# A change to a kernel

A Trainium2 kernel in Tile. Each change is traced through the code before it is run; then its result is given, and at the end why.

## The inputs

From the reference program:

~~~python
D_MODEL = 1024
BATCH = 1
SEQ = 256
DEPTH = 1
N_MEM = 256
HEAD_DIM = 64
FOX_HEADS = D_MODEL // HEAD_DIM
FOX_W = FOX_HEADS * HEAD_DIM
SB_HEADS = D_MODEL // HEAD_DIM
SB_W = SB_HEADS * HEAD_DIM
LRU_W = D_MODEL
LRU_BLOCKS = D_MODEL // HEAD_DIM
LRU_BW = LRU_W // LRU_BLOCKS
LRU_CONV = 4
LRU_C = 8.0
MEM_HEADS = 4
MEM_HD = D_MODEL // MEM_HEADS
MEM_W = MEM_HEADS * MEM_HD
N_BRANCH = 4
BRANCH_W = D_MODEL
D_FF = ((8 * D_MODEL // 3 + 255) // 256) * 256
FFN_CONV = 3
Q_BLOCK = 128
EPS = 1e-6
N_IN = 3 * FOX_W + FOX_HEADS + 2 * LRU_W + 3 * SB_W + MEM_W + N_BRANCH * D_MODEL
DEPTH_2 = 2
GRID_W = 64
CTX_LEN = 256
N_HEADS = 8
N_KV_HEADS = 2
HEAD_DIM_2 = 128
Q_PER_KV = N_HEADS // N_KV_HEADS
ROPE_THETA = 10000.0
GLA_HEADS = 4
GLA_DK = D_MODEL // 2 // GLA_HEADS
GLA_DV = D_MODEL // GLA_HEADS
GLA_RANK = 16
GLA_TAU = 16.0
GLA_CHUNK = 64
CONV_CH = D_MODEL
CONV_WIDTH = 31
D_FF_2 = -(-8 * D_MODEL // (3 * 256)) * 256
ALPHA = (2.0 * DEPTH_2) ** 0.25
def setup_inputs(seed=0):
    out = dict(first_inputs(seed))
    for name, value in second_inputs(seed + 1).items():
        if name != "x":
            out[name + "_2"] = value
    return out
def setup_inputs(seed=0):
    import zlib
    import numpy as np
    out = dict(_drawn_inputs(seed))
    spreads = {}
    factors = {'attn_norm_g': 6.676,
     'mem_norm_g': 8.0,
     'fox_q_norm_g': 8.0,
     'fox_k_norm_g': 8.0,
     'lru_conv_b': 5.65,
     'lru_b_a': 8.0,
     'lru_b_x': 8.0,
     'mem_q_norm_g': 8.0,
     'mem_k_norm_g': 8.0,
     'b_gate': 8.0,
     'ffn_norm_g': 4.93,
     'ffn_conv_b': 8.0,
     'ctx_2': 8.0,
     'c_ctx_2': 8.0,
     'b_ada_2': 6.706,
     'q_norm_2': 8.0,
     'k_norm_2': 8.0,
     'w_att_o_2': 7.4,
     'gla_w_a2_2': 8.0,
     'gla_b_a_2': 8.0,
     'gla_norm_2': 8.0,
     'conv_b_dw_2': 8.0,
     'conv_ln_g_2': 8.0,
     'conv_ln_b_2': 8.0}
    for name, (base, spread) in spreads.items():
        noise = np.random.default_rng([zlib.crc32(name.encode()), seed]).standard_normal(out[name].shape)
        drawn = base * np.exp(spread * noise) if base else spread * noise
        out[name] = jnp.asarray(drawn.astype(out[name].dtype))
    for name, factor in factors.items():
        out[name] = (out[name] * factor).astype(out[name].dtype)
    return out
~~~

## The kernel

This version passes the check below. Parts that the changes do not touch are left out, as marked.

~~~python
import math
from contextlib import ExitStack, contextmanager
from itertools import chain
import numpy as np
import concourse.bass as bass
import concourse.tile as tile
from concourse import mybir
F32 = mybir.dt.float32
F32R = mybir.dt.float32r
I32 = mybir.dt.int32
U8 = mybir.dt.uint8
AF = mybir.ActivationFunctionType
ALU = mybir.AluOpType
AX = mybir.AxisListType
P = 128
D = 1024
T = 256
KT = 8
FT = 22
EPS = 1e-6
ALPHA = 4.0 ** 0.25
# ... lines 22 to 24 left out
for _n, _w in (("foxq", D), ("foxk", D), ("foxv", D), ("foxf", 16), ("lrux", D), ("lrug", D),
               ("sbq", D), ("sbk", D), ("sbv", D), ("memq", D), ("gates", 4 * D)):
    C1[_n] = (_o, _o + _w)
    _o += _w
C2 = {}
_o = 0
for _n, _w in (("k", 256), ("v", 256), ("kg", 512), ("vg", D), ("glr", 32), ("q", D), ("qg", 512),
# ... lines 32 to 39 stand in the diff
         ("foxq", "F", 8), ("foxk", "F", 8), ("foxv", "V", 8),
         ("sbq", "F", 8), ("sbk", "F", 8), ("sbv", "V", 8), ("memq", "F", 8)]
    p += [(f"gb{n}", "F", 16) for n in range(4)]
    p += [("out", "F", 8), ("gu", "F", 2 * FT), ("dn", "D", 24)]
    for l in range(2):
# ... lines 45 to 51 stand in the diff
        o += n
    return pos, o
POS, NUNITS = _plan()
PV = {}
_o = 0
for _n, _w in (("attn_g", 8), ("mem_g", 8), ("bf", 1), ("fqg", 2), ("fkg", 2), ("lcw", 32), ("lcb", 8), ("lba", 8),
               ("lbx", 8), ("lam", 8), ("mqg", 2), ("mkg", 2), ("bgate", 32), ("ffn_g", 8), ("fcw", 66), ("fcb", 22),
               *[(f"{n}{l}", w) for l in range(2) for n, w in (
                   ("qn", 1), ("kn", 1), ("gn", 2), ("dw", 248), ("dwb", 8), ("clg", 8), ("clb", 8),
                   ("l1g", 8), ("l1b", 8), ("l2g", 8), ("l2b", 8), ("bada", 48))],
               ("c", 16)):
    PV[_n] = (_o, _o + _w)
    _o += _w
# ... lines 65 to 71 stand in the diff
CB = {}
_o = 0
for _n, _w in (("b64", P), ("nT", P), ("nones", P), ("cmask", T), ("smask", P), ("samask", P)):
    CB[_n] = (_o, _o + _w)
    _o += _w
NCB = _o
def _consts():
    c = np.zeros((P, NCC), np.float32)
    c1 = np.zeros((P, NCB), np.float32)
    i = np.arange(P)
    def put(n, v):
        d, t = (c, CC) if n in CC else (c1, CB)
        d[:, t[n][0]:t[n][1]] = v
    put("ident", np.eye(P))
# ... lines 86 to 92 stand in the diff
    put("smask", (i[:, None] < i[None]).astype(np.float32))
    put("samask", np.where(i[:, None] < i[None], 0.0, -BIG))
    t = np.arange(T)
    inv = 10000.0 ** (-np.arange(0, 64, 2, dtype=np.float32) / np.float32(64))
    inv = inv.astype(np.float32)
    ang = np.concatenate([(t // 64).astype(np.float32)[:, None] * inv, (t % 64).astype(np.float32)[:, None] * inv], -1)
    co, si = np.cos(ang).T, np.sin(ang).T
    put("cosx", np.concatenate([co, co], 0))
    put("sinx", np.concatenate([-si, si], 0))
    g = np.zeros((P, len(LEVELS), P), np.float32)
    for n, s in enumerate(LEVELS):
# ... lines 104 to 108 left out
def _pack(x):
    ws = np.zeros((NUNITS, P, 1024), np.float32)
    def f(m):
        return m.reshape(KT, P, m.shape[1] // P, P).transpose(2, 1, 0, 3)
    def putf(name, m):
        u = f(m)
        ws[POS[name]:POS[name] + len(u)] = u.reshape(len(u), P, 1024)
    def putpair(name, a, b):
        u = np.stack([f(a), f(b)], 1)
        u = u.reshape(-1, P, 1024)
        ws[POS[name]:POS[name] + len(u)] = u
    def putv(name, m):
# ... lines 121 to 137 stand in the diff
    putv("memv", wk[:, D:])
    for n in ("lrux", "lrug", "foxq", "foxk", "sbq", "sbk", "memq"):
        putf(n, w[:, slice(*C1[n])])
    for n in ("foxv", "sbv"):
        putv(n, w[:, slice(*C1[n])])
    g = w[:, slice(*C1["gates"])]
    for n in range(4):
        putpair(f"gb{n}", g[:, n * D:(n + 1) * D], x["w_branch"][0, n])
# ... lines 146 to 152 stand in the diff
        def col(n):
            return w[:, slice(*C2[n])]
        def per_head(m):
            return m.reshape(D, -1, P)[:, :, order].reshape(D, -1)
# ... lines 157 to 161 left out
        putv(f"vg{l}", col("vg"))
        gl = np.zeros((D, P), np.float32)
# ... lines 164 to 166 left out
        glu = col("glu")
        putpair(f"glu{l}", glu[:, D:], glu[:, :D])
        ga = col("gates")
        for n, o in enumerate(("w_att_o_2", "w_gla_o_2", "w_conv_o_2")):
# ... lines 171 to 177 stand in the diff
        v = v.reshape(-1, P).T
        a, b = PV[n]
        pv[:, a:a + v.shape[1]] = v
    vec("attn_g", x["attn_norm_g"][0])
    vec("mem_g", x["mem_norm_g"][0])
    pv[:16, PV["bf"][0]] = x["b_forget"][0]
    for n, k in (("fqg", "fox_q_norm_g"), ("fkg", "fox_k_norm_g")):
        pv[:64, PV[n][0]] = x[k][0]
        pv[64:, PV[n][0] + 1] = x[k][0]
# ... lines 187 to 210 left out
    cc = np.stack([x["c_2"][0].reshape(KT, P), x["c_ctx_2"].reshape(KT, P)], -1)
    pv[:, PV["c"][0]:PV["c"][1]] = cc.transpose(1, 0, 2).reshape(P, 16)
    wl = np.zeros((P, 2, KT, P), np.float32)
# ... lines 214 to 217 left out
    wff = x["w_in"][0][:, slice(*C1["foxf"])].reshape(KT, P, 16).transpose(1, 0, 2)
# ... lines 219 to 225 left out
    tok = np.stack([fm(x["x"][0]), fm(x["mem"][0]), fm(x["ctx_2"][0])])
# ... lines 227 to 231 left out
def run(*gens):
    for g in gens:
        for _ in g:
            pass
def step(g, n):
    for _ in range(n):
        if next(g, g) is g:
            return False
    return True
def weave(*parts):
    live = list(parts)
    while live:
        live = [(g, n) for g, n in live if step(g, n)]
# ... lines 245 to 255 left out
class Builder:
    AHEAD = 2
    def __init__(self, tc, a, ctx, order=None):
        self.tc, self.nc, self.a, self.ctx = tc, tc.nc, a, ctx
        self.n_lo = 0
        self.lo_pool = (3, 5)
        self.order, self.asked, self.ready = order, [], []
        self.n_ready = 0
# ... lines 264 to 269 stand in the diff
        self.stp = ep(name="stp", bufs=1, space=bass.MemoryType.PSUM)
    def act(self, out, in_, f=AF.Copy, **k):
        return self.nc.scalar.activation(out, in_, f, **k)
    def tt(self, out, a, b, op, eng=None):
        return (eng or self.nc.vector).tensor_tensor(out=out, in0=a, in1=b, op=op)
    def stt(self, out, a, s, b, op0, op1):
        return self.nc.vector.scalar_tensor_tensor(out=out, in0=a, scalar=s, in1=b, op0=op0, op1=op1)
# ... lines 277 to 279 left out
    def mm(self, out, l, r, start=True, stop=True, **k):
# ... lines 281 to 290 left out
    def cst(self, n):
        if n in CC:
            return self.cc[:, slice(*CC[n])]
        return self.cb[:, slice(*CB[n])]
    @contextmanager
    def pool(self, name, side=None):
        kw = {} if side is None else {"side": side}
        with self.tc.tile_pool(name=name, bufs=1, reuse_waits="tile", **kw) as p:
            yield p
    @contextmanager
    def phase(self, name, t1=6, t2=6, t4=0):
        old = getattr(self, "tmp", None)
        with self.pool(name) as p:
            self.tmp = (p, {"t1": t1, "t2": t2, "t4": t4})
            yield p
        self.tmp = old
    def t(self, name, w=T, rows=P):
        p, bufs = self.tmp
        tag = "t1" if w <= T else "t2" if w <= 512 else "t4"
        return p.tile([rows, w], F32, tag=tag, name=name, bufs=bufs[tag])
# ... lines 311 to 316 left out
    def split(self, src, hi, lo, eng=None):
        self.act(hi, src)
        self.tt(lo, src, hi.bitcast(F32), ALU.subtract, eng or self.lo_eng())
# ... lines 320 to 322 left out
    def unit(self, idx, n=1024):
        if self.order is None:
            self.asked.append((idx, n))
            return Null(), Null()
        assert self.order[len(self.asked)] == (idx, n)
        self.asked.append((idx, n))
        while self.n_ready < min(len(self.asked) + self.AHEAD, len(self.order)):
            self.ready.append(self.load(*self.order[self.n_ready]))
            self.n_ready += 1
        return self.ready.pop(0)
    def load(self, idx, n):
        raw = self.wp.tile([P, 1024], F32, tag="raw", name="raw", bufs=3)
# ... lines 335 to 340 left out
    def mm3(self, o, w, x, nk, xk, first=True, last=True):
        hi, lo = w
        xh, xl = x
        c = lambda t, k: t[:, k * P:(k + 1) * P]
        for k in range(nk):
            self.mm(o, c(hi, k), xh(xk + k), start=first and k == 0, stop=False)
        for k in range(nk):
            self.mm(o, c(hi, k), xl(xk + k), start=False, stop=False)
        for k in range(nk):
            self.mm(o, c(lo, k), xh(xk + k), start=False, stop=last and k == nk - 1)
    def pair(self, name, i, h, n=2):
        hh, hl = h
        ps = self.mmp.tile([P, 512], F32, tag="mm", name="mm")
# ... lines 354 to 357 left out
    def proj_pair(self, name, ft, ha, hb, N):
        out = []
        ps = None
        for j, (hh, hl) in enumerate((ha, hb)):
            if N == 512 or j == 0:
                ps = self.mmp.tile([P, 512], F32, tag="mm", name="mm")
            o = ps[:, :N] if N == 512 else ps[:, j * N:(j + 1) * N]
            w = self.unit(POS[name] + 2 * ft + j)
            self.mm3(o, w, (lambda k, hh=hh: hh[:, k], lambda k, hl=hl: hl[:, k]), KT, 0)
            out.append(o)
        return out
    def tok(self, name, c, h):
        hh, hl = h
        w = [self.unit(POS[name] + 2 * c + j) for j in range(2)]
        ps = self.mmp.tile([P, 512], F32, tag="mm", name="mm")
        for t in range(2):
            n = 0
            for x, part in ((hh, 0), (hl, 0), (hh, 1)):
                for k in range(KT):
                    wk = w[k // 4][part][:, (k % 4) * T:(k % 4 + 1) * T]
                    self.mm(ps[:, t * T:(t + 1) * T], x[:, k, t * P:(t + 1) * P], wk, start=n == 0, stop=n == 23)
                    n += 1
        return ps.rearrange("p (t c) -> p t c", t=2)
    def rsqrt(self, ps, w, n):
        v, r, t = self.t("nv", w), self.t("nr", w), self.t("nt", w)
        self.ts(v, ps, 1.0 / n, EPS, ALU.mult, ALU.add)
        self.ts(r.bitcast(I32), v.bitcast(I32), -0.5, float(0x5F377000), ALU.mult, ALU.add)
        for c in (1.5009, 1.5000006):
            self.tt(t, r, r, ALU.mult)
            self.stt(t, t, -0.5, v, ALU.mult, ALU.mult)
# ... lines 388 to 394 stand in the diff
        ps = self.st()[:, :T]
        self.mm(ps, self.ones(), s)
        return ps
    def total_sq(self, x):
        ps = self.st()[:, :T]
        for f in range(0, KT, 4):
# ... lines 401 to 403 left out
            self.tt(a, a, b, ALU.add)
            for j in range(2):
                self.mm(ps, self.ones(), a[:, j * T:(j + 1) * T], start=f + j == 0, stop=f + j == 5)
        return ps
    def rms_h(self, x, g, hh, hl):
        r = self.rsqrt(self.total_sq(x), T, D)
        for f in range(KT):
            t = self.t("ht")
            self.stt(t, x[:, f], self.pvc(g, f), r, ALU.mult, ALU.mult)
            self.split(t, hh[:, f], hl[:, f])
# ... lines 414 to 417 left out
    def modulate(self, x, xc, sc, sh, hh, hl):
        r = self.ln_core(x, xc)
        for f in range(KT):
            t = self.t("ht")
            self.stt(t, xc[:, f], sc[:, f:f + 1], r, ALU.mult, ALU.mult)
            self.act(hh[:, f], t, AF.Identity, bias=sh[:, f:f + 1])
            self.stt(hl[:, f], t, sh[:, f:f + 1], hh[:, f].bitcast(F32), ALU.add, ALU.subtract)
    def post(self, z, g, b):
        r = self.ln_core(z, z)
        for f in range(KT):
            t = self.t("ht")
            self.stt(t, z[:, f], self.pvc(g, f), r, ALU.mult, ALU.mult)
            self.act(z[:, f], t, AF.Identity, bias=self.pvc(b, f))
    def attend(self, q, segs, vt, nd, evac):
        nk = len(segs) * T
        nkt = nk // P
        prs = []
        for qt in range(2):
# ... lines 436 to 444 left out
            self.ts(pr[:, :nk], pr[:, :nk], rs, None, ALU.mult)
            prs.append(pr)
        pts = []
        for i in range(0, nkt, 2):
            ps = self.ps("pt")
            for kt in range(i, i + 2):
                for qt in range(2):
                    o = (kt - i) * T + qt * P
                    self.nc.tensor.transpose(ps[:, o:o + P], prs[qt][:, kt * P:(kt + 1) * P], self.cst("ident"))
            pt = self.t("ptsb", 512)
            (self.act if i == 0 else self.nc.vector.tensor_copy)(pt, ps)
            pts.append(pt)
        ov = self.ps("av")
        for d in range(nd):
            for kt in range(nkt):
# ... lines 460 to 498 stand in the diff
            weave((fox, 2), (self.branch(1, h, yl, acc, False), 1))
            ys = newy()
            stick = self.stick(h, ys, bp)
            step(stick, 3)
            bf = self.branch(0, h, yf, acc, False)
            weave((stick, 3), (bf, 1))
            run(bf)
            run(self.branch(2, h, ys, acc, False))
            mx = newy()
# ... lines 508 to 518 stand in the diff
                self.act(gp[:, 2:], pg)
                c = self.t("cv")
                w = lambda i: self.pvc("fcw", i * FT + ft)
                self.ts(c, gp[:, 0:T], w(0), self.pvc("fcb", ft), ALU.mult, ALU.add)
                self.stt(c, gp[:, 1:1 + T], w(1), c, ALU.mult, ALU.add)
# ... lines 524 to 530 stand in the diff
        for f in range(KT):
            self.act(mx[0][:, f], acc[:, f], scale=0.5)
            self.stt(mx[1][:, f], acc[:, f], 0.5, mx[0][:, f].bitcast(F32), ALU.mult, ALU.subtract)
    def gated(self, name, ft, h, y, acc, first, bias):
        pg, py = self.proj_pair(name, ft, h, y, T)
        t = self.t("gt")
        self.act(t, pg, AF.Tanh, bias=bias, scale=0.5)
        if first:
            self.stt(acc[:, ft], t, 1.0, py, ALU.add, ALU.mult)
        else:
            self.stt(t, t, 1.0, py, ALU.add, ALU.mult)
            self.tt(acc[:, ft], acc[:, ft], t, ALU.add, self.nc.gpsimd)
    def branch(self, n, h, y, acc, first):
        for ft in range(KT):
            self.gated(f"gb{n}", ft, h, y, acc, first, self.hbg[:, n * 8 + ft:n * 8 + ft + 1])
            yield
    def mem_kv(self, mh, mk, mv):
        for f in range(0, KT, 2):
            self.mem_norm(self.pair("memk", f, mh), mk[:, f:f + 2], self.pvs("mkg"))
            yield
            self.act(mv[:, :, f * P:f * P + T], self.tok("memv", f // 2, mh))
            yield
    def mem(self, h, mk, mv, y):
        for f in range(0, KT, 2):
            mq = self.t("mq", 512).rearrange("p (f n) -> p f n", n=T)
            self.mem_norm(self.pair("memq", f, h), mq, self.mqg)
            self.attend([mq[:, 0], mq[:, 1]], [[mk[:, f], mk[:, f + 1]]],
                        lambda kt, d: mv[:, kt, (f + d) * P:(f + d + 1) * P], 2,
                        lambda ov: [self.psplit(ov[:, d * T:(d + 1) * T], y[0][:, f + d], y[1][:, f + d])
                                    for d in range(2)])
            yield
    def mem_norm(self, ps, out, g):
        raw, sq = self.t("hraw", 512), self.t("hsq", 512)
# ... lines 564 to 571 left out
    def lru(self, h, y, bp):
        nc = self.nc
        for f in range(0, KT, 2):
            ps = self.pair("lrux", f, h)
            xc = bp.tile([P, 2, T], F32, tag="xc", name="xc", bufs=2)
# ... lines 577 to 598 left out
    def lru_tile(self, f, xc, ga, y):
        nc = self.nc
        ps = self.ps("lr")
# ... lines 602 to 608 left out
        self.act(av, nl, AF.Exp, scale=-1.0)
# ... lines 610 to 613 left out
        self.tt(ix, ix, th, ALU.mult)
        nc.vector.tensor_tensor_scan(out=th, data0=av, data1=ix, initial=0.0, op0=ALU.mult, op1=ALU.add)
        self.stt(th, th, 0.25, ga, ALU.mult, ALU.mult)
        self.split(th, y[0][:, f], y[1][:, f])
    def fox(self, h, y, bp):
        nc = self.nc
        ps = self.st()
        wf = self.wff
        n = 0
        for x, w in ((h[0], wf[0]), (h[1], wf[0]), (h[0], wf[1])):
            for k in range(KT):
                self.mm(ps[:16, :T], w[:, k * 16:(k + 1) * 16], x[:, k], start=n == 0, stop=n == 23)
                n += 1
        z, e = self.t("fz", rows=16), self.t("fe", rows=16)
        ncf = bp.tile([16, T], F32, tag="ncf", name="ncf")
        self.act(z, ps[:16, :T], AF.Identity, bias=self.pvc("bf")[:16])
# ... lines 630 to 636 stand in the diff
        def norm(ps, tag, g):
            raw, sq = self.t("hraw", 512), self.t("hsq", 512)
            self.act(raw, ps)
            self.act(sq, ps, AF.Square)
            st = self.st()
            self.mm(st, self.cst("b64"), sq)
            r = self.rsqrt(st, 512, 64)
            out = [bp.tile([P, 2, T], F32, tag=f"{tag}{i}", name=f"{tag}{i}", bufs=2) for i in range(2)]
            for i in range(2):
                self.stt(flat(out[i]), raw, g[:, i:i + 1], r, ALU.mult, ALU.mult)
            return out
        spare = (64, 0)
        for f in range(0, KT, 2):
            qz = norm(self.pair("foxq", f, h), "qz", self.fqg)
            for i, row in enumerate(spare):
# ... lines 652 to 682 left out
                nc.tensor.transpose(pt[:, o:o + P], s[:, c:c + P], self.cst("ident"))
# ... lines 684 to 688 left out
        self.act(out, out, AF.Exp, scale=-1.0)
# ... lines 690 to 718 left out
    def stick_head(self, q, k):
# ... lines 720 to 722 left out
        self.mm(z[:, :T], k[:, :P], q)
        self.mm(z[:, T:384], k[:, P:], q[:, P:], start=False, skip_group_check=True)
        e = self.t("se", 384)
        self.softplus_abs(e, z[:, :384])
        self.stt(e, z[:, :384], 0.0, e, ALU.max, ALU.add)
        self.tt(dg(e), dg(e), self.cst("smask").unsqueeze(1).to_broadcast([P, 2, P]), ALU.mult, nc.gpsimd)
        kw = dict(start=False, stop=True, skip_group_check=True)
        self.mm(z[:, :T], self.cst("nT"), e[:, :T], **kw)
        self.mm(z[:, P:T], self.cst("nones"), e[:, T:384], **kw)
        self.mm(z[:, T:384], self.cst("nT"), e[:, T:384], **kw)
        w = self.t("sw", 384)
        self.tt(dg(w), dg(z[:, :384]), self.cst("samask").unsqueeze(1).to_broadcast([P, 2, P]), ALU.add)
# ... lines 735 to 768 stand in the diff
    def ada_steps(self, l, out):
        nc = self.nc
        for g in range(6):
            ps = self.adp.tile([P, 512], F32, tag="ad", name="ad")
            for k in range(KT):
                raw = self.wp.tile([P, 1024], F32, tag="raw", name="wada", bufs=3)
                nc.sync.dma_start(raw, self.a["wa"][l * 48 + g * KT + k])
                for j in range(4):
                    self.mm(ps[j * 32:(j + 1) * 32, :T], self.sc[:, k], raw[:, j * T:(j + 1) * T], start=k == 0,
                            stop=k == KT - 1)
                if k < KT - 1:
                    yield
            s = self.cp.tile([P, T], F32, tag="adas", name="adas")
            self.act(s, ps[:, :T])
            pt = ps[:, T:]
            for b in range(2):
                nc.tensor.transpose(pt[:, b * P:(b + 1) * P], s[:, b * P:(b + 1) * P], self.cst("ident"))
            for v in range(2):
                src = pt.rearrange("p (b j c) -> p j b c", b=2, j=4)[:, :, :, v]
                o = PV[f"bada{l}"][0] + g * 8
                self.tt(out[v][:, g * 8:(g + 1) * 8].rearrange("p (j b) -> p j b", b=2), src,
                        self.pv[:, o:o + 8].rearrange("p (j b) -> p j b", b=2), ALU.add)
# ... lines 791 to 793 left out
            yield
    def qk_norm(self, ps, out, g):
        raw, sq = self.t("hraw", 512), self.t("hsq", 512)
# ... lines 797 to 809 left out
    def gla_in(self, l, h, bp, with_q):
# ... lines 811 to 813 left out
        vg = [None, None]
# ... lines 815 to 822 left out
        def pair(hp):
# ... lines 824 to 829 left out
            vg[hp] = bp.tile([P, 2, 512], F32, tag="vg", name="vg", bufs=2)
# ... lines 831 to 834 left out
    def kv_in(self, l, h, bp, tag=""):
# ... lines 836 to 838 left out
        self.act(vt, self.tok(f"v{l}", 0, h))
        return kt, vt
    def gates_cum(self, glr, hp):
        nc = self.nc
        cum = self.t("cum", 1024).rearrange("p (d h n) -> p d h n", d=2, h=2)
        for d in range(2):
            ps = self.ps("gz")
            for i in range(2):
                hd = 2 * hp + i
                self.mm(ps[:, i * T:(i + 1) * T], self.w2[:, d, hd * P:(hd + 1) * P], glr)
            e = self.t("ge", 512)
            self.softplus_abs(e, ps)
            self.stt(e, ps, 0.0, e, ALU.min, ALU.subtract)
            for i in range(2):
# ... lines 853 to 859 stand in the diff
        nc = self.nc
        cum = self.gates_cum(glr, hp)
        yield
        if new_S is not None:
            self.gla_state(hp, qk, vg, cum, new_S)
            yield
        qkp = qk[:, 2 * hp:2 * hp + 2]
# ... lines 867 to 869 left out
        for li, sz in enumerate(LEVELS):
            nb = T // (2 * sz)
            F = self.t("gF", 1024).rearrange("p (h w n) -> p h w n", h=2, w=2)
            for i in range(2):
                v = lambda t: t.rearrange("p (b two s) -> p b two s", two=2, s=sz)
                B, C, FQ, FK = v(cum[:, 0, i]), v(cum[:, 1, i]), v(F[:, i, 0]), v(F[:, i, 1])
# ... lines 876 to 896 left out
        ps = self.ps("ga").rearrange("p (h b n) -> p h b n", h=2, n=P)
# ... lines 898 to 933 left out
    def gla_state(self, hp, qk, vg, cum, S):
# ... lines 935 to 938 left out
        self.act(w, w, AF.Exp, scale=1.0 / 16.0)
        for d in range(2):
            self.tt(w[:, d], w[:, d], qk[:, 2 * hp:2 * hp + 2, 1], ALU.mult)
        for i in range(2):
            hd = 2 * hp + i
            pt = self.ps("gt")
            for d in range(2):
                for jt in range(2):
                    c = (2 * d + jt) * P
                    nc.tensor.transpose(pt[:, c:c + P], w[:, d, i, jt * P:(jt + 1) * P], self.cst("ident"))
            kt = self.t("gkt", 512)
            self.act(kt, pt)
            ps = self.ps("gs").rearrange("p (d n) -> p d n", d=2)
            for d in range(2):
                for jt in range(2):
                    c = (2 * d + jt) * P
# ... lines 955 to 965 stand in the diff
                     for c in "hl")
    def ctx_memory(self, l, h, bp, keep):
        qk, vg, glr, gates, pairs = self.gla_in(l, h, bp, False)
        S = keep.tile([P, 2, 4, T], F32, tag="ct", name="S")
        run(gates, pairs[0])
        cum = self.gates_cum(glr, 0)
        self.gla_state(0, qk, vg, cum, S)
        run(pairs[1])
        cum = self.gates_cum(glr, 1)
        self.gla_state(1, qk, vg, cum, S)
        kt, vt = self.kv_in(l, h, keep)
        return kt, vt, S
    def attention(self, l, h, y, kt, vt, mem, bp):
        nd = 1
        for f in range(0, KT, 2):
            q = bp.tile([P, 2, T], F32, tag="q", name="q", bufs=2)
# ... lines 982 to 993 left out
        for ft, yp in enumerate(yps):
# ... lines 995 to 1002 left out
    def glu(self, l, h, yps):
        nc = self.nc
        for ft, yp in enumerate(yps):
            pg, pa = self.proj_pair(f"glu{l}", ft, h, h, T)
            t = self.t("gt")
            self.act(t, pg, AF.Tanh, scale=0.5)
            nc.gpsimd.memset(yp[:, :15], 0.0)
            nc.gpsimd.memset(yp[:, 15 + T:], 0.0)
            self.stt(yp[:, 15:15 + T], t, 1.0, pa, ALU.add, ALU.mult)
            yield
    def mix(self, l, h, x, ada, mem, bp, keep, then=None):
        nc = self.nc
        self.act(x, x, scale=ALPHA)
        qk, vg, glr, gates, pairs = self.gla_in(l, h, bp, True)
        S = mem[2] if mem else None
        new_S = None if mem else keep.tile([P, 2, 4, T], F32, tag="S", name="S")
        gla = [self.gla_pair(l, hp, qk, vg, glr, S, new_S) for hp in range(2)]
        run(gates)
        kt, vt = self.kv_in(l, h, bp if mem else keep, "x" if mem else "")
        if mem:
            self.rope(kt)
# ... lines 1024 to 1031 stand in the diff
                yield
        att = self.attention(l, h, ya, kt, vt, mem, bp)
        conv = self.conv(l, yps, ca)
        side = chain(pairs[0], self.glu(l, h, yps), pairs[1])
        step(att, 1)
        for i in range(16):
            step(att, 1)
            step(side, 1)
            if i >= 4:
                step(gla[0], 1)
# ... lines 1042 to 1047 stand in the diff
            step(g0, 1)
            step(conv, 2)
        run(gla[1], g0)
        yg = newy()
        for f in range(0, KT, 2):
# ... lines 1053 to 1055 left out
            for j in range(2):
                sj = s[:, j * T:(j + 1) * T]
                self.tt(sj, sj, qk[:, f // 2, j], ALU.mult, nc.gpsimd)
                self.split(sj, yg[0][:, f + j], yg[1][:, f + j])
            step(conv, 2)
        g1 = gated(1, yg)
        step(g1, 3)
        run(conv)
        yc = newy()
        r = self.ln_core(ca, ca)
        for f in range(KT):
            t = self.t("ht")
            self.stt(t, ca[:, f], self.pvc(f"clg{l}", f), r, ALU.mult, ALU.mult)
            self.act(t, t, AF.Silu, bias=self.pvc(f"clb{l}", f))
            self.split(t, yc[0][:, f], yc[1][:, f])
        run(g1, gated(2, yc))
# ... lines 1072 to 1074 left out
        self.halve(acc, mx)
        for f in range(0, KT, 2):
            ps = self.pair(f"out{l}", f, mx)
            for j in range(2):
                self.stt(x[:, f + j], ps[:, j * T:(j + 1) * T], ada[:, 16 + f + j:17 + f + j], x[:, f + j],
# ... lines 1080 to 1119 stand in the diff
            self.ts(t, self.pvs(n), 0.5, None, ALU.mult)
        self.spl, e = c("spl", 8), c("spe", 8)
        self.softplus_abs(e, self.pvs("lam"))
        self.ts(self.spl, self.pvs("lam"), 0.0, None, ALU.min)
        self.tt(self.spl, e, self.spl, ALU.subtract)
        self.ts(self.spl, self.spl, 4.0, None, ALU.mult)
        self.fqg = c("fqgs", 2)
        self.ts(self.fqg, self.pvs("fqg"), 0.125, None, ALU.mult)
        self.mqg = c("mqgs", 2)
        self.ts(self.mqg, self.pvs("mqg"), 1.0 / 16.0, None, ALU.mult)
        self.qns = c("qns", 2)
        for l in range(2):
            self.ts(self.qns[:, l:l + 1], self.pvc(f"qn{l}"), P ** -0.5, None, ALU.mult)
        self.hm = c("hm", 2)
        nc.gpsimd.memset(self.hm, 0.0)
        nc.gpsimd.memset(self.hm[:64, 0:1], 0.125)
        nc.gpsimd.memset(self.hm[64:, 1:2], 0.125)
        for l in range(2):
            self.ts(self.pvs(f"dw{l}"), self.pvs(f"dw{l}"), 0.5, None, ALU.mult)
        self.sc = cp.tile([P, KT, 32], F32, tag="sc", name="sc")
        nc.gpsimd.memset(self.sc, 0.0)
        self.act(self.sc[:, :, 0:2], self.pvs("c").rearrange("p (k v) -> p k v", v=2), AF.Silu)
class Tiles:
    def __init__(self, t):
        self.t = t
    def __getitem__(self, i):
        return self.t[i[1]][(i[0],) + i[2:]]
def program(tc, a, out, stage, order):
    nc = tc.nc
    with ExitStack() as ctx:
        b = Builder(tc, a, ctx, order)
# ... lines 1151 to 1184 stand in the diff
def build(tc, a, out, stage="all"):
    order = program(Null(), Null(), Null(), stage, None)
    program(tc, a, out, stage, order)
def kernel(**inputs):
    import concourse.bacc as _bacc
    from concourse.bass_utils import run_bass_kernel_spmd as _run
# ... lines 1191 to 1200 left out
~~~

## The check

Each version is built for the chip and then run in the instruction-level simulator with its race detector on. The run must end, and the outputs must be finite and agree with the reference within bounds. A version can fail by a data race, a semaphore race, a deadlock, NaN or inf, wrong values, a read of memory that it has not written, or a refusal by the build. The simulator fills memory that was never written with NaN and refuses most reads of bytes that still belong to an earlier tile. Tile gives a tile its slot at its first write; tiles of one tag take their slots in the order in which the code first writes them, while other ready work may be reordered; a deadlock over slots is found when the kernel is built.

## Change 1, to the kernel above

~~~diff
--- before.py
+++ after.py
@@ -32,8 +32,7 @@
                ("r", D), ("glu", 2 * D), ("gates", 3 * D)):
     C2[_n] = (_o, _o + _w)
     _o += _w
-HALVES = ((6, 5), (6, 5))
-WHOLE = ((8, 8, 6),)
+CHUNKS = (8, 8, 6)
 LEVELS = (128, 64, 32, 16, 8, 4, 2, 1)
 def _plan():
     p = [("memk", "F", 8), ("memv", "V", 8), ("lrux", "F", 8), ("lrug", "F", 8),
@@ -45,7 +44,7 @@
         p += [(f"k{l}", "F", 2), (f"v{l}", "V", 2), (f"kg{l}", "F", 4), (f"vg{l}", "V", 8), (f"glr{l}", "F", 1),
               (f"q{l}", "F", 8), (f"qg{l}", "F", 4), (f"r{l}", "F", 8), (f"glu{l}", "F", 16)]
         p += [(f"gb{n}_{l}", "F", 16) for n in range(3)]
-        p += [(f"out{l}", "F", 8), (f"gu{l}", "F", 2 * FT), (f"dn{l}", "D", 32 if l == 0 else 24)]
+        p += [(f"out{l}", "F", 8), (f"gu{l}", "F", 2 * FT), (f"dn{l}", "D", 24)]
     pos, o = {}, 0
     for name, _, n in p:
         pos[name] = o
@@ -65,7 +64,7 @@
 NPV = _o
 CC = {}
 _o = 0
-for _n, _w in (("ident", P), ("ones", T), ("cosx", T), ("sinx", T)):
+for _n, _w in (("ident", P), ("cosx", T), ("sinx", T)):
     CC[_n] = (_o, _o + _w)
     _o += _w
 NCC = _o
@@ -86,7 +85,6 @@
     put("b64", i[:, None] // 64 == i[None] // 64)
     put("nT", -(i[:, None] >= i[None]).astype(np.float32))
     put("nones", -1.0)
-    put("ones", 1.0)
     m = np.zeros((P, T), np.float32)
     m[:, P:] = np.where(i[None] <= i[:, None], 0.0, -BIG)
     put("cmask", m)
@@ -121,17 +119,15 @@
         n = m.shape[1] // T
         u = m.reshape(2, 4, P, n, T).transpose(3, 0, 2, 1, 4).reshape(2 * n, P, 1024)
         ws[POS[name]:POS[name] + len(u)] = u
-    def putd(name, m, sets):
-        o, k0 = POS[name], 0
-        for chunks in sets:
-            for ft in range(KT):
-                k = k0
-                for n in chunks:
-                    blk = m[k * P:(k + n) * P, ft * P:(ft + 1) * P]
-                    ws[o, :, :n * P] = blk.reshape(n, P, P).transpose(1, 0, 2).reshape(P, n * P)
-                    k += n
-                    o += 1
-            k0 += sum(chunks)
+    def putd(name, m):
+        o = POS[name]
+        for ft in range(KT):
+            k = 0
+            for n in CHUNKS:
+                blk = m[k * P:(k + n) * P, ft * P:(ft + 1) * P]
+                ws[o, :, :n * P] = blk.reshape(n, P, P).transpose(1, 0, 2).reshape(P, n * P)
+                k += n
+                o += 1
     w = x["w_in"][0]
     wk = x["w_mem_kv"][0]
     putf("memk", wk[:, :D])
@@ -146,7 +142,7 @@
     putf("out", x["w_out"][0])
     up = x["w_up"][0]
     putpair("gu", up[:, :FT * P], up[:, FT * P:])
-    putd("dn", x["w_down"][0], WHOLE)
+    putd("dn", x["w_down"][0])
     order = np.concatenate([np.arange(0, P, 2), np.arange(1, P, 2)])
     for l in range(2):
         w = x["w_in_2"][l]
@@ -171,7 +167,7 @@
             putpair(f"gb{n}_{l}", ga[:, n * D:(n + 1) * D], x[o][l])
         putf(f"out{l}", x["w_out_2"][l])
         putpair(f"gu{l}", x["w_ff_gate_2"][l], x["w_ff_up_2"][l])
-        putd(f"dn{l}", x["w_ff_down_2"][l], HALVES if l == 0 else WHOLE)
+        putd(f"dn{l}", x["w_ff_down_2"][l])
     wa = x["w_ada_2"].reshape(2, KT, P, 6, 1024).transpose(0, 3, 1, 2, 4).reshape(96, P, 1024)
     pv = np.zeros((P, NPV), np.float32)
     def vec(n, v):
@@ -264,6 +260,12 @@
         ep = lambda **k: ctx.enter_context(tc.tile_pool(**k))
         self.cp = ep(name="cp", bufs=1)
         self.wp = ep(name="wp", bufs=3)
+        cp = self.cp
+        self.cc = cp.tile([P, NCC], F32, tag="cc", name="cc")
+        self.pv = cp.tile([P, NPV], F32, tag="pv", name="pv")
+        self.gm = cp.tile([P, len(LEVELS), P], U8, tag="gm", name="gm")
+        self.ones_t = cp.tile([P, T], F32, tag="ones", name="ones")
+        self.nc.gpsimd.memset(self.ones_t, 1.0)
         self.mmp = ep(name="mmp", bufs=3, space=bass.MemoryType.PSUM)
         self.adp = ep(name="adp", bufs=1, space=bass.MemoryType.PSUM)
         self.atp = ep(name="atp", bufs=3, space=bass.MemoryType.PSUM)
@@ -388,7 +390,7 @@
             self.stt(r, t, c, r, ALU.add, ALU.mult)
         return r
     def ones(self):
-        return self.cst("ones")[:, :P]
+        return self.ones_t[:, :P]
     def total(self, x):
         s = self.t("fsum")
         self.nc.vector.tensor_reduce(out=s, in_=x.rearrange("p f n -> p n f"), axis=AX.X, op=ALU.add)
@@ -460,39 +462,46 @@
                 self.mm(ov[:, d * T:(d + 1) * T], vt(kt, d), pts[kt // 2][:, kt % 2 * T:kt % 2 * T + T], start=kt == 0,
                         stop=kt == nkt - 1)
         evac(ov)
-    def block1(self, xt, fill):
+    def block1(self, xt, ct, fill):
         nc = self.nc
         with self.pool("b1") as bp, self.phase("b1t", t1=7, t2=7):
-            hh = bp.tile([P, KT, T], F32R, tag="hh", name="hh")
-            hl = bp.tile([P, KT, T], F32R, tag="hl", name="hl")
-            h = (hh, hl)
             def newy():
                 return tuple(Tiles([bp.tile([P, T], F32R, tag="y" + c, name="y" + c, bufs=16) for _ in range(KT)])
                              for c in "hl")
-            self.cb = bp.tile([P, NCB], F32, tag="cb", name="cb")
             memt = bp.tile([P, KT, T], F32, tag="acc", name="memt")
-            nc.sync.dma_start(memt, self.a["tok"][1])
+            for i in range(0, KT, 2):
+                nc.sync.dma_start(memt[:, i:i + 2], self.a["tok"][1, :, i:i + 2])
+            nc.sync.dma_start(self.pv, self.a["pv"])
             mh = newy()
             self.rms_h(memt, "mem_g", *mh)
-            self.rms_h(xt, "attn_g", hh, hl)
+            mk = bp.tile([P, KT, T], F32, tag="mk", name="mk")
+            mv = bp.tile([P, 2, D], F32, tag="mv", name="mv")
+            kv = self.mem_kv(mh, mk, mv)
+            step(kv, 1)
+            nc.sync.dma_start(xt, self.a["tok"][0])
+            h = self.new_h()
+            self.rms_h(xt, "attn_g", *h)
+            self.setup()
+            self.cb = bp.tile([P, NCB], F32, tag="cb", name="cb")
+            nc.sync.dma_start(self.cb, self.a["cst1"])
             wr = self.t("wfr", P)
-            nc.scalar.dma_start(self.cb, self.a["cst1"])
-            nc.scalar.dma_start(wr, self.a["wff"].rearrange("p k c -> p (k c)"))
+            nc.sync.dma_start(wr, self.a["wff"].rearrange("p k c -> p (k c)"))
             self.wff = [bp.tile([P, P], F32R, tag=f"wff{q}", name=f"wff{q}") for q in "hl"]
             self.split(wr, *self.wff, eng=nc.vector)
-            mk = bp.tile([P, KT, T], F32, tag="mk", name="mk")
-            mv = bp.tile([P, 2, D], F32, tag="mv", name="mv")
-            run(self.mem_kv(mh, mk, mv))
+            run(kv)
+            nc.sync.dma_start(ct, self.a["tok"][2])
             acc = bp.tile([P, KT, T], F32, tag="acc", name="acc")
             ym = newy()
-            mem = self.mem(h, mk, mv, ym)
-            run(mem)
+            run(self.mem(h, mk, mv, ym))
             self.wl = bp.tile([P, 2, KT, P], F32, tag="mk", name="wl")
-            nc.scalar.dma_start(self.wl, self.a["wl"])
+            nc.sync.dma_start(self.wl, self.a["wl"])
+            gf = bp.tile([P, len(LEVELS), P], F32, tag="mv", name="gf")
+            nc.sync.dma_start(gf, self.a["gm"])
+            nc.vector.tensor_copy(self.gm, gf)
             yl = newy()
             lru = self.lru(h, yl, bp)
             step(lru, 1)
-            weave((self.branch(3, h, ym, acc, True), 1), (lru, 1))
+            weave((self.branch(3, h, ym, acc, True), 1), (lru, 1), (fill, 1))
             yf = newy()
             fox = self.fox(h, yf, bp)
             step(fox, 3)
@@ -508,11 +517,9 @@
             self.halve(acc, mx)
             for f in range(0, KT, 2):
                 self.residual(xt, self.pair("out", f, mx), f)
-        with self.pool("b1f") as bp, self.phase("b1ft", t1=10, t2=4):
-            hh = bp.tile([P, KT, T], F32R, tag="hh", name="hh")
-            hl = bp.tile([P, KT, T], F32R, tag="hl", name="hl")
-            self.rms_h(xt, "ffn_g", hh, hl)
-            step(fill, 8)
+            h = self.new_h()
+            self.rms_h(xt, "ffn_g", *h)
+        with self.pool("b1f") as bp, self.phase("b1ft", t1=10, t2=6):
             def hidden(ft, pg):
                 gp = bp.tile([P, 2 + T], F32, tag="gp", name="gp", bufs=3)
                 nc.gpsimd.memset(gp[:, :2], 0.0)
@@ -524,7 +531,7 @@
                 self.stt(c, gp[:, 2:2 + T], w(2), c, ALU.mult, ALU.add)
                 self.act(c, c, AF.Silu)
                 return c
-            self.ffn("gu", "dn", (hh, hl), T, WHOLE, hidden, lambda ps, f, si: self.residual(xt, ps, f), bp)
+            yield from self.ffn("gu", "dn", h, hidden, lambda ps, f: self.residual(xt, ps, f), bp)
     def residual(self, xt, ps, ft):
         self.tt(xt[:, ft:ft + 2], ps.rearrange("p (f n) -> p f n", n=T), xt[:, ft:ft + 2], ALU.add)
     def halve(self, acc, mx):
@@ -630,7 +637,7 @@
         self.softplus_abs(e, z)
         self.ts(z, z, 0.0, None, ALU.min)
         self.tt(e, e, z, ALU.subtract)
-        nc.vector.tensor_tensor_scan(out=ncf, data0=self.cst("ones")[:16], data1=e, initial=0.0, op0=ALU.mult,
+        nc.vector.tensor_tensor_scan(out=ncf, data0=self.ones_t[:16], data1=e, initial=0.0, op0=ALU.mult,
                                      op1=ALU.add)
         cm = self.cst("cmask")
         rows = ((0, P), (P, 384))
@@ -735,34 +742,30 @@
         self.act(dg(w), dg(w), AF.Exp)
         self.act(w[:, P:T], z[:, P:T], AF.Exp)
         return w
-    def ffn(self, gu, dn, h, N, sets, hidden, down, bp):
-        hb = 13 if N == 512 else 22
+    def ffn(self, gu, dn, h, hidden, down, bp):
+        hid = []
+        for ft in range(FT):
+            pg, pu = self.proj_pair(gu, ft, h, h, T)
+            s = hidden(ft, pg)
+            self.tt(s, s, pu, ALU.mult)
+            a = bp.tile([P, T], F32R, tag="hidh", name="hidh", bufs=FT)
+            b = bp.tile([P, T], F32R, tag="hidl", name="hidl", bufs=FT)
+            self.split(s, a, b)
+            hid.append((a, b))
+            yield
         base = POS[dn]
-        ft = 0
-        for si, chunks in enumerate(sets):
-            nk = sum(chunks)
-            hid = []
-            for _ in range(nk):
-                pg, pu = self.proj_pair(gu, ft, h, h, N)
-                s = hidden(ft, pg)
-                self.tt(s, s, pu, ALU.mult)
-                a = bp.tile([P, N], F32R, tag="hidh", name="hidh", bufs=hb)
-                b = bp.tile([P, N], F32R, tag="hidl", name="hidl", bufs=hb)
-                self.split(s, a, b)
-                hid.append((a, b))
-                ft += 1
-            g = 512 // N
-            for f in range(0, KT, g):
-                ps = self.mmp.tile([P, 512], F32, tag="mm", name="mm")
-                for j in range(g):
-                    k = 0
-                    for ci, n in enumerate(chunks):
-                        w = self.unit(base, n * P)
-                        base += 1
-                        self.mm3(ps[:, j * N:(j + 1) * N], w, (lambda q: hid[q][0], lambda q: hid[q][1]), n, k,
-                                 first=ci == 0, last=ci == len(chunks) - 1)
-                        k += n
-                down(ps, f, si)
+        for f in range(0, KT, 2):
+            ps = self.mmp.tile([P, 512], F32, tag="mm", name="mm")
+            for j in range(2):
+                k = 0
+                for n in CHUNKS:
+                    w = self.unit(base, n * P)
+                    base += 1
+                    self.mm3(ps[:, j * T:(j + 1) * T], w, (lambda q: hid[q][0], lambda q: hid[q][1]), n, k,
+                             first=k == 0, last=k + n == FT)
+                    k += n
+            down(ps, f)
+            yield
     def ada(self, l):
         out = [self.cp.tile([P, 48], F32, tag=f"ada{l}{v}", name=f"ada{l}{v}") for v in range(2)]
         return out, self.ada_steps(l, out)
@@ -853,7 +856,7 @@
                 o, a = cum[:, d, i], e[:, i * T:(i + 1) * T]
                 if d:
                     o, a = o[:, ::-1], a[:, ::-1]
-                nc.vector.tensor_tensor_scan(out=o, data0=self.cst("ones"), data1=a, initial=0.0, op0=ALU.mult,
+                nc.vector.tensor_tensor_scan(out=o, data0=self.ones_t, data1=a, initial=0.0, op0=ALU.mult,
                                              op1=ALU.add)
         return cum
     def gla_pair(self, l, hp, qk, vg, glr, S, new_S):
@@ -955,11 +958,12 @@
                     self.mm(ps[:, d], kt[:, c:c + P], vg[hp][:, jt, i * T:(i + 1) * T], start=jt == 0,
                             stop=jt == 1)
             self.act(S[:, :, hd], ps)
-    def new_h(self, bp):
-        return tuple(bp.tile([P, KT, T], F32R, tag="h" + c, name="h" + c) for c in "hl")
-    def modulated(self, x, ada, bp, h):
-        xc = bp.tile([P, KT, T], F32, tag="D", name="xc")
-        self.modulate(x, xc, ada[:, 8:16], ada[:, 0:8], *h)
+    def new_h(self, pool=None):
+        return tuple((pool or self.hp).tile([P, KT, T], F32R, tag="h" + c, name="h" + c) for c in "hl")
+    def modulated(self, x, ada, j, h=None):
+        h = h or self.new_h()
+        xc = self.hp.tile([P, KT, T], F32, tag="D", name="xc")
+        self.modulate(x, xc, ada[:, j * 8 + 8:j * 8 + 16], ada[:, j * 8:j * 8 + 8], *h)
         return h
     def new_y(self, bp):
         return tuple(Tiles([bp.tile([P, T], F32R, tag="y" + c, name="y" + c, bufs=12) for _ in range(KT)])
@@ -1024,8 +1028,8 @@
         yps = [bp.tile([P, T + 30], F32, tag="yp", name="yp", bufs=8) for _ in range(KT)]
         newy = lambda: self.new_y(bp)
         ya = newy()
-        ca = bp.tile([P, KT, T], F32, tag="D", name="ca")
-        acc = bp.tile([P, KT, T], F32, tag="acc", name="acc")
+        ca = self.hp.tile([P, KT, T], F32, tag="D", name="ca")
+        acc = None
         def gated(n, y):
             for ft in range(KT):
                 self.gated(f"gb{n}_{l}", ft, h, y, acc, n == 0, 0.0)
@@ -1042,6 +1046,12 @@
             if i >= 6:
                 step(conv, 1)
         run(att, side, gla[0])
+        acc = bp.tile([P, 4, T], F32, tag="vg", name="acc", bufs=2)
+        acc = [acc[:, f] for f in range(4)]
+        for _ in range(2):
+            a = bp.tile([P, 2, T], F32, tag="q", name="acc", bufs=2)
+            acc += [a[:, 0], a[:, 1]]
+        acc = Tiles(acc)
         g0 = gated(0, ya)
         for _ in range(8):
             step(gla[1], 2)
@@ -1080,40 +1090,20 @@
                          ALU.mult, ALU.add)
         self.post(x, f"l1g{l}", f"l1b{l}")
         return kt, vt, new_S
-    def layer_ffn(self, l, xs, mods, bp, fill):
-        ns = len(xs)
-        N = ns * T
-        hh = bp.tile([P, KT, N], F32R, tag="hh", name="hh")
-        hl = bp.tile([P, KT, N], F32R, tag="hl", name="hl")
-        for s in range(ns):
-            c = slice(s * T, (s + 1) * T)
-            xc = bp.tile([P, KT, T], F32, tag="xc", name="xc", bufs=ns)
-            self.modulate(xs[s], xc, mods[s][:, 32:40], mods[s][:, 24:32], hh[:, :, c], hl[:, :, c])
-            self.act(xs[s], xs[s], scale=ALPHA)
-        fill()
+    def layer_ffn(self, l, h, x, ada, bp):
+        self.act(x, x, scale=ALPHA)
         def hidden(ft, pg):
-            t = self.t("cv", N)
+            t = self.t("cv")
             self.act(t, pg, AF.Silu)
             return t
-        def down(ps, f, si):
+        def down(ps, f):
             for j in range(2):
-                fi, s = (f + j, 0) if N == T else (f, j)
-                self.stt(xs[s][:, fi], ps[:, j * T:(j + 1) * T], mods[s][:, 40 + fi:41 + fi], xs[s][:, fi],
+                self.stt(x[:, f + j], ps[:, j * T:(j + 1) * T], ada[:, 40 + f + j:41 + f + j], x[:, f + j],
                          ALU.mult, ALU.add)
-        self.ffn(f"gu{l}", f"dn{l}", (hh, hl), N, HALVES if l == 0 else WHOLE, hidden, down, bp)
-    def setup(self, xt, ct):
+        return self.ffn(f"gu{l}", f"dn{l}", h, hidden, down, bp)
+    def setup(self):
         nc, cp = self.nc, self.cp
-        self.cc = cp.tile([P, NCC], F32, tag="cc", name="cc")
-        self.pv = cp.tile([P, NPV], F32, tag="pv", name="pv")
-        nc.scalar.dma_start(self.pv, self.a["pv"])
-        nc.scalar.dma_start(self.cc, self.a["cst"])
-        nc.sync.dma_start(xt, self.a["tok"][0])
-        nc.scalar.dma_start(ct, self.a["tok"][2])
-        self.gm = cp.tile([P, len(LEVELS), P], U8, tag="gm", name="gm")
-        with self.pool("gmf") as p:
-            gf = p.tile([P, len(LEVELS), P], F32, tag="gf", name="gf")
-            nc.scalar.dma_start(gf, self.a["gm"])
-            nc.vector.tensor_copy(self.gm, gf)
+        nc.sync.dma_start(self.cc, self.a["cst"])
         c = lambda n, w: cp.tile([P, w], F32, tag=n, name=n)
         self.hbg, self.hba, self.hbx = c("hbg", 32), c("hba", 8), c("hbx", 8)
         for t, n in ((self.hbg, "bgate"), (self.hba, "lba"), (self.hbx, "lbx")):
@@ -1151,34 +1141,48 @@
         rp = ctx.enter_context(b.pool("xp", "right"))
         xt = rp.tile([P, KT, T], F32, tag="xt", name="xt")
         ct = rp.tile([P, KT, T], F32, tag="ct", name="ct")
-        b.setup(xt, ct)
-        ada0, fill0 = b.ada(0)
-        ada1, fill1 = b.ada(1)
-        if stage in ("all", "b1"):
-            b.block1(xt, fill0)
+        b.hp = ctx.enter_context(b.pool("hp"))
+        (ax0, ac0), fill0 = b.ada(0)
+        (ax1, ac1), fill1 = b.ada(1)
+        ffn = b.block1(xt, ct, fill0)
+        for i in range(FT):
+            step(ffn, 1)
+            step(fill0, 2)
+        run(fill0)
+        if stage == "all":
+            h = b.modulated(ct, ac0, 0)
+        run(ffn)
         if stage == "b1":
             nc.sync.dma_start(out, xt)
             return b.asked
-        run(fill0)
-        with b.pool("m0") as bp, b.phase("m0t", t1=5, t2=6, t4=3):
-            h = b.modulated(ct, ada0[1], bp, b.new_h(bp))
-            nxt = []
-            mem = b.mix(0, h, ct, ada0[1], None, bp, bp,
-                        lambda: nxt.append(b.modulated(xt, ada0[0], bp, b.new_h(bp))))
-            b.mix(0, nxt[0], xt, ada0[0], mem, bp, bp)
-        with b.pool("f0") as bp, b.phase("f0t", t1=7, t2=4):
-            b.layer_ffn(0, [ct, xt], [ada0[1], ada0[0]], bp, lambda: step(fill1, 24))
-        with b.pool("m1") as bp, b.phase("m1t", t1=5, t2=6, t4=3):
-            b.post(ct, "l2g0", "l2b0")
-            hc = b.modulated(ct, ada1[1], bp, b.new_y(bp))
-            step(fill1, 8)
-            b.post(xt, "l2g0", "l2b0")
-            h = b.modulated(xt, ada1[0], bp, b.new_h(bp))
-            mem = b.ctx_memory(1, hc, bp, rp)
-            step(fill1, 8)
-            b.mix(1, h, xt, ada1[0], mem, bp, bp)
-        with b.pool("f1") as bp, b.phase("f1t", t1=7, t2=4):
-            b.layer_ffn(1, [xt], [ada1[0]], bp, lambda: run(fill1))
+        nxt = []
+        with b.pool("m0") as bp, b.phase("m0t", t1=7, t2=8, t4=3):
+            mem = b.mix(0, h, ct, ac0, None, bp, bp, lambda: nxt.append(b.modulated(xt, ax0, 0)))
+            b.mix(0, nxt[0], xt, ax0, mem, bp, bp, lambda: nxt.append(b.modulated(ct, ac0, 24 // 8)))
+        with b.pool("h2") as h2:
+            with b.pool("f0") as bp, b.phase("f0t", t1=10, t2=6):
+                ffn = b.layer_ffn(0, nxt[1], ct, ac0, bp)
+                for i in range(FT):
+                    step(ffn, 1)
+                    step(fill1, 1)
+                h = b.modulated(xt, ax0, 3)
+                run(ffn)
+                b.post(ct, "l2g0", "l2b0")
+                hc = b.modulated(ct, ac1, 0, b.new_h(h2))
+                ffn = b.layer_ffn(0, h, xt, ax0, bp)
+                for i in range(8):
+                    step(ffn, 1)
+                    step(fill1, 1)
+                run(ffn)
+                b.post(xt, "l2g0", "l2b0")
+                h = b.modulated(xt, ax1, 0)
+            with b.pool("m1") as bp, b.phase("m1t", t1=7, t2=8, t4=3):
+                mem = b.ctx_memory(1, hc, bp, rp)
+                b.mix(1, h, xt, ax1, mem, bp, bp)
+                h = b.modulated(xt, ax1, 3)
+        run(fill1)
+        with b.pool("f1") as bp, b.phase("f1t", t1=10, t2=6):
+            run(b.layer_ffn(1, h, xt, ax1, bp))
             b.post(xt, "l2g1", "l2b1")
         nc.sync.dma_start(out, xt)
         return b.asked
~~~

### Trace

1. Hunks in order.
- `CHUNKS = (8, 8, 6)` replaces HALVES/WHOLE, and `dn0` shrinks from 32 to 24 units.
- `ones` leaves CC; `putd` walks a single chunk set.
- `__init__` allocates `cc`, `pv`, `gm` and `ones_t` in `cp`, with a GpSimd memset.
- `ones()` and two scans read `ones_t`.
- `block1` becomes a generator with `ct` and `fill`, split loads, `h` from `hp`, and `gf` in tag `mv`.
- `ffn` becomes a generator with a fixed width T and `hidh`/`hidl` at FT slots.
- `new_h`/`modulated` use `hp` tags `hh`, `hl`, `D` and an index `j`.
- In `mix`, `ca` moves to `hp`, and `acc` is assembled from tags `vg` and `q`.
- `layer_ffn` handles one stream and `setup` is shortened.
- `program` has a new schedule for `fill0`, `fill1` and the modulations.

2. Do packing and reading of `dn` agree? 8 feature tiles times 3 chunks is 24 units, and 8+8+6 = 22 = FT. In `ffn`, f=0, j=0 reads units base..base+2 with k = 0, 8, 16. `first=k == 0` holds for the first and `last=k + n == FT` gives 16+6 = 22 for the third. The last trip (f=6, j=1) reads units 21..23. They match, and each bank half is started and stopped once, j=0 wholly before j=1.

3. Who writes the constants before their first read? `ones_t` is memset over all 128 partitions of fp32 SBUF in `__init__`, a legal GpSimd write. `pv` is loaded before `self.rms_h(memt, "mem_g", *mh)`. `cc` is loaded in `setup()`, after `step(kv, 1)`. That step runs `mem_norm`, whose body is left out, so whether it reads `cc` cannot be seen. Visible uses of `ident` (attend, ada_steps, fox_head, gla_state) come after `setup()`. `mqg` is read in `mem`, also after it. `xt` is loaded before its rms_h, `ct` before its modulation.

4. Do reused tags in `b1` cycle? `memt` holds `acc` and is last read in rms_h; the new `acc` is first written in branch 3. `wl` takes `mk` and `gf` takes `mv` after `run(self.mem(...))`, the last reader of both. `gf` is 8*128 = 1024 columns, the size of `mv`. Each successor follows its predecessor's last reader in program order.

5. How far does the weave carry `fill0`? `weave` keeps a part until `step` returns False, so `(fill, 1)` runs all of `fill0` inside `block1`. It needs `self.sc` and `ident`, both set by `setup()`. Later `step(fill0, 2)` calls meet an exhausted generator and return False. Thus `ac0` and `ax0` are complete in all 48 columns before any modulation of layer 0.

6. Is the single `hp` slot for `hh`/`hl` safe? `block1` takes attn h, then ffn h after its branches. 22 outer steps run ft 0..21: the first reaches the yield after ft=0, the 22nd the one after ft=21. Only then does `modulated(ct, ac0, 0)` write a new h, and the remaining yields are down-projections reading `hid`. In f0 the same holds: 22 steps, then `modulated(xt, ax0, 3)`. `hc` has its own pool `h2`. The next h for xt follows `run(ffn)`. No old h is read after its successor's first write in the printed order. The place where `then` is called is left out.

7. Is `acc` in `mix` sound? `vg` has two slots of 512*2 floats = 4 KiB; `[P, 4, T]` is also 4 KiB. The third `vg` tile takes the slot of `vg[0]`, whose reader gla[0] ended in `run(att, side, gla[0])`; `vg[1]` stays for gla[1]. The two `q` tiles follow `run(att)`. 4+2+2 = 8 tiles, indexed through `Tiles`; the closure `gated` sees the reassigned `acc` because its body runs later.

8. Does each read of `ax1`/`ac1` follow its group? In `ada_steps` group g handles k = 0..7, yields after k = 0..6 (`if k < KT - 1`), then writes columns g*8..g*8+7 and yields once more: 8 steps per group. The calls are `step(fill1, 1)` 22 times, then 8 times.
- After 22 steps: groups 0 and 1 finished at steps 8 and 16; group 2 is at its sixth k. `modulated(ct, ac1, 0, ...)` reads columns 0:16, which are written.
- After 30 steps: group 2 finished at step 24; group 3 has had k = 0..5. `modulated(xt, ax1, 0)` reads 0:16 and `mix` reads 16:24. Both are written.

9. The next read is `h = b.modulated(xt, ax1, 3)` inside `m1`. With j=3 it passes `ada[:, 32:40]` as scale and `ada[:, 24:32]` as shift. Those are groups 4 and 3, which would be written at steps 40 and 32. Is `fill1` advanced in between? `ctx_memory` and `mix` receive no fill, and the mix call passes no `then`. The only other use is `run(fill1)`, after the `m1` and `h2` blocks close. So the program issues the reads while no instruction before them writes the columns. The dependencies Tile derives follow program order, so the later write of group 3 merely waits for the earlier read.

10. Could those bytes hold something? `ax1` is a `cp` tile, allocated in a pool open from the start under its own tag `ada10`, with no predecessor under that tag. Its columns 24:40 have had no writer. The first `self.stt(t, xc[:, f], sc[:, f:f + 1], r, ...)` takes `ax1[:, 32:33]` as its scalar, memory never written. If the read were not refused, NaN would flow from there into h.

11. Remaining places. `run(fill1)` after `m1` needs no temporaries of a phase, only `wp`, `cp` and `adp`. `layer_ffn` reads `ada[:, 40:48]` in `down`, group 5, complete by then. The space total cannot be formed, since `gla_in`, fox and `wp` tiles are partly left out; `hp` takes 24 KiB for good, while N=512 hidden tiles and the per-pool h tiles disappear. A leftover `cst("ones")` in an unseen line cannot be judged.

12. Weighing: the certain fault on every schedule is the layer 1 FFN modulation reading `ax1[:, 24:40]` after only 30 of the 40 steps needed. It is forecast to surface as a read of never-written memory; the same event seen as NaN is the near alternative, and a space refusal is only possible.

Verdict before the run: it reads memory that it has not written, or goes out of bounds (chance of passing: 3 in 100).

### Result

The version read memory that it had not written, or went out of bounds.

~~~text
RuntimeError: Attempt to read data for sbuf tensor ada10_88 (id: 14) accessed memory that's uninitialized
~~~

## Trying a fix

Steps 8 to 10 of the trace found this fault: `ada10` in the message is `ax1`, and `modulated(xt, ax1, 3)` reads columns 24:40 after 30 steps of `fill1`. A repair must finish groups 3 and 4 first; moving the existing `run(fill1)` ahead of that call does so.

~~~diff
--- before.py
+++ after.py
@@ -1180,6 +1180,6 @@
                 mem = b.ctx_memory(1, hc, bp, rp)
                 b.mix(1, h, xt, ax1, mem, bp, bp)
+                run(fill1)
                 h = b.modulated(xt, ax1, 3)
-        run(fill1)
         with b.pool("f1") as bp, b.phase("f1t", t1=10, t2=6):
             run(b.layer_ffn(1, h, xt, ax1, bp))
~~~

The remaining 18 of 48 steps now come before the call, so columns 24:48 are written before both the modulation and the later `down` read them. `fill1` takes its tiles from `wp`, `cp` and `adp`, all open throughout, so the move adds no space. The remaining risk is a numerical fault or a race late in layer 1 that the stopped run hid; no printed line points to one. Chance of passing: 88 in 100.

The patched version passed the check.

The run confirms that the uninitialized read is gone and that no hidden fault stopped the check; the patched version was not run on a chip. The patch cures the fault and takes back nothing else of change 1. Group 5 is now issued before the modulation too, which reads none of its columns. Raising `range(8)` to `range(18)` in the second layer 0 FFN would also reach step 40; no run tested it.

## Why change 1 failed

The rule comes from the code: a generator writes only as far as it has been stepped, and a write placed later in program order cannot feed an earlier read. The older kernel was protected by `step(fill1, 24)` and two `step(fill1, 8)`, 40 steps before its `modulate`. A chip would be harmed (not run): the FFN scale and shift would be whatever SBUF held.

The trace in hindsight. Step 9 decided it, on the count made in step 8: 30 steps against the 32 and 40 that columns 24:32 and 32:40 need. Recounted, both hold. One statement in step 4 is false: it calls the 1024 columns of `gf` the size of `mv`, but `mv` is `[P, 2, D]`, 2048 columns. `gf` is the smaller and fits the slot, so the step's conclusion and the verdict do not change. Step 10 named the `ax1[:, 32:33]` scalar as the first bad read; the message confirms the tensor but not the column. The run of change 1 reached this read, so neither the space doubt of step 11 nor the tag reuse that steps 4 and 7 found sound made the build refuse it. Steps 3, 6 and 11 leaned on left-out lines (`mem_norm`, the place of `then`, the remaining allocations) and said so. The trace named no second fault, and the patched version passed with only `run(fill1)` moved.

To carry over. When a change moves a consumer of a tile that a stepped generator fills, or changes how many steps the generator is given, count the steps issued before that consumer against the step at which its own columns are written, and look on which side the final `run` stands.
